# A change to a kernel

A Trainium2 kernel in raw Bass. Each change is traced through the code before it is run; then its result is given, and at the end why.

## The inputs

From the reference program:

~~~python
D_MODEL = 1024
BATCH = 1
SEQ = 1024
DEPTH = 2
N_MIXERS = 2
N_LAYERS_A = (DEPTH + 1) // 2
N_LAYERS_B = DEPTH // 2
CHUNK = 64
EPS = 1e-6
GDN_HEADS = 8
GDN_DK = 128
GDN_DV = 128
GDN_CONV = 4
GDN_QK = GDN_HEADS * GDN_DK
GDN_V = GDN_HEADS * GDN_DV
GDN_QKV = 2 * GDN_QK + GDN_V
GDN_IN = 2 * GDN_QK + 2 * GDN_V + 2 * GDN_HEADS
GLA_HEADS = 4
GLA_DK = D_MODEL // 2 // GLA_HEADS
GLA_DV = D_MODEL // GLA_HEADS
GLA_GATE_RANK = 16
GLA_TAU = 16.0
GLA_K = GLA_HEADS * GLA_DK
GLA_V = GLA_HEADS * GLA_DV
GLA_IN = 2 * GLA_K + 2 * GLA_V + GLA_GATE_RANK
D_FF = 2816
FFN_CONV = 3
kernel_name = "hybrid_gdn_gla_convglu_sandwich"
_drawn_inputs = setup_inputs
def setup_inputs(seed: int = 0) -> dict:
    key = jax.random.key(seed)
    ks = jax.random.split(key, 20)
    f32 = jnp.float32
    nrm = lambda k, shape, scale: jax.random.normal(k, shape, f32) * scale
    gain = lambda k, shape: 1.0 + 0.05 * jax.random.normal(k, shape, f32)
    dt = jnp.exp(jax.random.uniform(ks[4], (N_LAYERS_A, GDN_HEADS), f32,
                                    np.log(1e-3), np.log(1e-1)))
    return {
        "x": jax.random.normal(ks[0], (BATCH, SEQ, D_MODEL), f32),
        "gdn_w_in": nrm(ks[1], (N_LAYERS_A, D_MODEL, GDN_IN), D_MODEL ** -0.5),
        "gdn_conv_w": nrm(ks[2], (N_LAYERS_A, GDN_CONV, GDN_QKV), GDN_CONV ** -0.5),
        "gdn_a_log": jnp.log(jax.random.uniform(ks[3], (N_LAYERS_A, GDN_HEADS), f32, 1.0, 16.0)),
        "gdn_dt_bias": dt + jnp.log(-jnp.expm1(-dt)),
        "gdn_o_norm": gain(ks[5], (N_LAYERS_A, GDN_DV)),
        "gdn_w_out": nrm(ks[6], (N_LAYERS_A, GDN_V, D_MODEL), GDN_V ** -0.5),
        "gla_w_in": nrm(ks[7], (N_LAYERS_B, D_MODEL, GLA_IN), D_MODEL ** -0.5),
        "gla_w_gate_up": nrm(ks[8], (N_LAYERS_B, GLA_GATE_RANK, GLA_K), GLA_GATE_RANK ** -0.5),
        "gla_gate_bias": nrm(ks[9], (N_LAYERS_B, GLA_K), 0.1),
        "gla_o_norm": gain(ks[10], (N_LAYERS_B, GLA_DV)),
        "gla_w_out": nrm(ks[11], (N_LAYERS_B, GLA_V, D_MODEL), GLA_V ** -0.5),
        "mix_pre_norm": gain(ks[12], (DEPTH, D_MODEL)),
        "mix_post_norm": gain(ks[13], (DEPTH, D_MODEL)),
        "ffn_pre_norm": gain(ks[14], (DEPTH, D_MODEL)),
        "ffn_post_norm": gain(ks[15], (DEPTH, D_MODEL)),
        "ffn_w_up": nrm(ks[16], (DEPTH, D_MODEL, 2 * D_FF), D_MODEL ** -0.5),
        "ffn_conv_w": nrm(ks[17], (DEPTH, FFN_CONV, 2 * D_FF), FFN_CONV ** -0.5),
        "ffn_w_down": nrm(ks[18], (DEPTH, D_FF, D_MODEL), D_FF ** -0.5),
    }
def setup_inputs(seed=0):
    import zlib
    import numpy as np
    out = dict(_drawn_inputs(seed))
    spreads = {}
    factors = {}
    for name, (base, spread) in spreads.items():
        noise = np.random.default_rng([zlib.crc32(name.encode()), seed]).standard_normal(out[name].shape)
        drawn = base * np.exp(spread * noise) if base else spread * noise
        out[name] = __import__('jax').numpy.asarray(drawn.astype(out[name].dtype))
    for name, factor in factors.items():
        out[name] = (out[name] * factor).astype(out[name].dtype)
    return out
~~~

## The kernel

This version passes the check below. Parts that the changes do not touch are left out, as marked.

~~~python
# ... lines 1 to 3 stand in the diff
P = 128
T = 1024
D = 1024
KT = D // P
NT = T // P
HALF = 512
EPS = 1e-6
F32 = mybir.dt.float32
F32R = mybir.dt.float32r
# ... lines 13 to 16 left out
FT = D_FF // P
UP_TILES = 2 * FT
PAIR = 2
# ... lines 20 to 28 stand in the diff
def semaphores(nc, ctx, tag):
    made = []
    def sem(name):
        made.append(ctx.enter_context(nc.semaphore(tag + name)))
        return made[-1]
# ... lines 34 to 40 left out
def product3(pe, out, w_hi, w_lo, x_hi, x_lo, first, last):
    pe.matmul(out, w_hi, x_hi, start=first, stop=False)
    pe.matmul(out, w_hi, x_lo, start=False, stop=False)
    return pe.matmul(out, w_lo, x_hi, start=False, stop=last)
def ffn(nc, ctx, layer, w_up, conv_w, w_down, x_hi, x_lo, acc):
    sb, ps = buffers(nc, ctx)
    n_ = f"f{layer}_"
    sem = semaphores(nc, ctx, n_)
    raw = [sb(f"{n_}raw{i}", [P, D]) for i in range(RING)]
    w_hi = [sb(f"{n_}whi{i}", [P, D], F32R) for i in range(RING)]
    w_lo = [sb(f"{n_}wlo{i}", [P, D], F32R) for i in range(RING)]
# ... lines 52 to 63 left out
    s_conv = sem("conv_done")
# ... lines 65 to 69 left out
    s_free = sem("down_bank_free")
    def slot(c):
        return c % RING
    def turn(g, c):
        return 2 * g + c // RING
# ... lines 75 to 158 left out
        for half in range(2):
# ... lines 160 to 209 left out
        rows = slice(b // 2 * P, (b // 2 + 1) * P)
# ... lines 211 to 249 left out
def token_pass(nc, tag, consts, x_in, x_out, post_gain, pre_gain, x_hi, x_lo, acc=None, lead=None,
               mixed=None, w_out=None):
    ident, eps = consts["ident"], consts["eps"]
    ctx = ExitStack()
    with ctx:
        sb, ps = buffers(nc, ctx)
        n_ = tag + "_"
        sem = semaphores(nc, ctx, n_)
        def ring(name, shape, dt=F32, n=2):
            return [sb(f"{n_}{name}{i}", shape, dt) for i in range(n)]
        xt, xn, xs = (ring(x, [P, D]) for x in ("xt", "xn", "xs"))
        ss, std, rms = (ring(x, [P, 2]) for x in ("ss", "std", "rms"))
        post = sb(n_ + "post", [P, D])
        pre = sb(n_ + "pre", [P, D])
        turned = lead["turned"] if lead else [ps(f"{n_}turned{i}", [P, KT, P]) for i in range(2)]
        s_gain = sem("gains_loaded")
        s_xin = [sem(f"x_arrived{i}") for i in range(2)]
        s_xout = [sem(f"x_stored{i}") for i in range(2)]
        s_mstd = sem("m_deviation")
        s_post = sem("m_normed")
        s_xn = sem("x_updated")
        s_xstd = sem("x_deviation")
        s_xs = sem("x_normed")
        s_turn = sem("x_turned")
        s_xhi = sem("x_high")
        s_free = sem("turned_free")
# ... lines 276 to 287 left out
            s_ohi, s_olo = sem("mixed_high"), sem("mixed_low")
            s_m = sem("m_product_done")
# ... lines 290 to 294 left out
        def m_of(c, s):
            if w_out is not None:
                return m_ps[s][:, :]
            return acc[:, bass.ds(c, 1), :].rearrange("p a d -> p (a d)")
# ... lines 299 to 320 left out
            def load_x(c, s):
                sp.dma_start(xt[s][:, :], x_in[bass.ds(c, 1), :, :].rearrange("a p d -> p (a d)")) \
                    .then_inc(s_xin[s], 16)
# ... lines 324 to 326 left out
            def store(c, s):
                if x_out is not None:
                    sp.wait_ge(s_xn, c + 1)
                    sp.dma_start(x_out[bass.ds(c, 1), :, :].rearrange("a p d -> p (a d)"), xn[s][:, :]) \
                        .then_inc(s_xout[s], 16)
                else:
                    sp.wait_ge(s_xs, c + 1)
# ... lines 334 to 368 left out
            def m_deviation(i, s):
                if w_out is not None:
                    act.wait_ge(s_m, i * 2 + s + 1)
                if lead:
                    act.wait_ge(lead["added"], lead["added_before"] + 2 * (i * 2 + s + 1))
                if not first(i):
                    act.wait_ge(s_post, i * 2 + s - 1)
                act.activation(squares[:, :], m_of(i * 2 + s, s), ACT.Square, accum_out=ss[s][:, 0:1])
                act.drain()
                act.activation(std[s][:, 0:1], ss[s][:, 0:1], ACT.Sqrt, scale=1.0 / D,
                               bias=eps[:, 0:1]).then_inc(s_mstd, 1)
            def x_deviation(i, s):
                if post_gain is not None:
                    act.wait_ge(s_xn, i * 2 + s)
                else:
                    act.wait_ge(s_xin[1 - s], 16 * (i + s))
                act.activation(squares[:, :], updated[1 - s][:, :], ACT.Square, accum_out=ss[1 - s][:, 1:2])
                act.drain()
                act.activation(std[1 - s][:, 1:2], ss[1 - s][:, 1:2], ACT.Sqrt, scale=1.0 / D,
                               bias=eps[:, 0:1]).then_inc(s_xstd, 1)
# ... lines 389 to 488 left out
            def product(s, half, kt):
                cols = slice(half * HALF, (half + 1) * HALF)
                return product3(pe, m_ps[s][:, cols], o_hi[s][:, kt, :], o_lo[s][:, kt, :], w_hi[:, kt, cols],
                                w_lo[:, kt, cols], kt == 0, kt == KT - 1)
# ... lines 493 to 516 left out
    sb, _ = buffers(nc, ctx)
    ident = sb("ident", [P, P])
    upper = sb("upper", [P, P])
    ones = sb("ones", [P, P])
    eps = sb("eps", [P, 1])
# ... lines 522 to 546 left out
    return dict(ident=ident, upper=upper, ones=ones, eps=eps, masks=masks, ident_made=ident_made,
                masks_made=masks_made)
def first_pass(nc, consts, x_in, pre_gain, x_hi, x_lo):
    ident, eps = consts["ident"], consts["eps"]
    ctx = ExitStack()
    with ctx:
        sb, ps = buffers(nc, ctx)
        sem = semaphores(nc, ctx, "first_")
        RINGS = 4
        xt = [sb(f"first_xt{c}", [P, D]) for c in range(NT)]
        xs = [sb(f"first_xs{c}", [P, D]) for c in range(RINGS)]
        squares = sb("first_squares", [P, D])
        pre = sb("first_pre", [P, D])
        ss, std, rms = (sb(f"first_{x}", [P, NT]) for x in ("ss", "std", "rms"))
        turned = [ps(f"first_turned{i}", [P, KT, P]) for i in range(RINGS)]
        s_made = sem("identity_made")
        s_gain = sem("gain_loaded")
        s_x = [sem(f"x_arrived{c}") for c in range(NT)]
        s_std, s_xs = sem("x_deviation"), sem("x_normed")
        s_turn, s_hi, s_lo = sem("x_turned"), sem("x_high"), sem("x_low")
# ... lines 567 to 634 left out
B = 16
BLOCK8 = 136
JOINS = (4, 5, 6)
SLOTS = 2
def token_logits(pe, out, x_hi, x_lo, w_hi, w_lo):
    for half in range(2):
        t = slice(half * HALF, (half + 1) * HALF)
        for kt in range(KT):
            last = product3(pe, out[:, t], w_hi[:, kt, :], w_lo[:, kt, :], x_hi[:, kt, t], x_lo[:, kt, t],
                            kt == 0, kt == KT - 1)
    return last
def wide(column, n=P):
# ... lines 647 to 657 stand in the diff
        w_hi = [sb(f"g_whi{i}", [P, D], F32R) for i in range(SLOTS)]
        w_lo = [sb(f"g_wlo{i}", [P, D], F32R) for i in range(SLOTS)]
        pad = GDN_TAPS - 1
        u = [sb(f"g_u{i}", [P, pad + T]) for i in range(2)]
        taps = sb("g_taps", [P, 3 * H, GDN_TAPS])
        qT, kT, vT = (sb(f"g_{x}T", [P, T]) for x in "qkv")
        def chunks(name):
            return sb("g_" + name, [P, NT, P])
        kt = chunks("kt")
        kn = chunks("kn")
        kb = chunks("kb")
        vb = chunks("vb")
        decay = chunks("decay")
        from_start = chunks("fromstart")
        aT = chunks("aT")
        first = chunks("first")
        firstT = chunks("firstT")
        inv = chunks("inv")
        invT = chunks("invT")
        cT = chunks("cT")
        m1 = chunks("m1")
        attn = m1
        columns = sb("g_columns", [P, T])
        cumT = sb("g_cumT", [H * NT, P])
        wTn = chunks("wTn")
        qdT = chunks("qdT")
        on = chunks("on")
        zc = sb("g_zc", [P, T])
# ... lines 686 to 694 left out
        g_y, g_abs, g_den, g_log = (sb(f"g_gate{x}", [P, H, NT]) for x in ("y", "abs", "den", "log"))
        logitsT = m1[0:2 * H, :, :].rearrange("p c t -> p (c t)")
        chunk_decay = sb("g_cd", [P, NT])
        gain = sb("g_gain", [P, 1])
        ssk, stdk, rsk, ssq, stdq, rq = (sb(f"g_{x}", [P, NT]) for x in ("ssk", "stdk", "rsk", "ssq", "stdq", "rq"))
        factor = sb("g_factor", [P, NT])
# ... lines 701 to 706 stand in the diff
        lane_a = sb("g_lanea", [P, 2 * BLOCK8])
        lane_x = sb("g_lanex", [P, 2 * BLOCK8])
# ... lines 709 to 712 left out
        pa = ps("g_pa", [P, T])
        pm = ps("g_pm", [P, T])
        pt = ps("g_pt", [P, 2 * T])
# ... lines 716 to 721 left out
        def by_chunk(x, at=0):
# ... lines 723 to 732 left out
        s_a = sem("projection_half_done")
        s_u = sem("projection_half_evicted")
        s_conv, s_silu = sem("conv_done"), sem("conv_activated")
# ... lines 736 to 738 left out
        s_dm, s_dx = sem("decay_exponent_made"), sem("decay_exps_made")
# ... lines 740 to 745 left out
        s_ct, s_m1p, s_m1 = sem("coupling_made"), sem("coupling_product_done"), sem("coupling_product_copied")
        s_x, s_t = sem("join_products_done"), sem("blocks_joined")
        s_g, s_ap = sem("query_key_products_done"), sem("query_key_products_decayed")
        s_vtok, s_vb = sem("values_by_token_in_psum"), sem("values_scaled")
        s_kb, s_kn = sem("keys_decayed_from_start"), sem("keys_decayed_to_end")
        s_qd = sem("queries_decayed")
        s_w, s_wn = sem("w_product_done"), sem("w_copied")
        s_vnp, s_vn = sem("new_value_done"), sem("new_value_copied")
        s_kdp, s_state = sem("chunk_output_done"), sem("state_updated")
        s_oc, s_sqo = sem("output_copied"), sem("output_squares_made")
# ... lines 756 to 761 stand in the diff
            return isinstance(h, int) and h == H - 1
        def slot(k):
# ... lines 764 to 766 left out
        def halves(h, k, half):
            return 2 * (4 * h + k + 1) + half + 1
        block = ctx.enter_context(nc.Block())
        def heads(engine, body, after):
            body(0)
            with engine.Fori(1, H - 1) as h:
                body(h)
            body(H - 1)
            after(H)
        @block.sync
        def _(sp):
# ... lines 778 to 782 left out
            def store(h):
                sp.wait_ge(s_og, h + 1)
                sp.dma_start(mixed[bass.ds(h, 1), :, :].rearrange("a p t -> p (a t)"), zc[:, :]) \
                    .then_inc(s_ost, 16)
# ... lines 787 to 792 left out
            def load_columns(h):
                if not peeled(h):
                    sp.wait_ge(s_dx, 2 * h)
                sp.dma_start(columns[:, :], cum_rows[bass.ds(h, 1), :].partition_broadcast(P)).then_inc(s_col, 16)
            sp.wait_ge(s_cumT, 1)
            sp.dma_start(cum_rows.rearrange("h (c t) -> (h c) t", c=NT), cumT[:, :]).then_inc(s_rows, 16)
            sp.wait_ge(s_rows, 16)
            load_columns(0)
            def body(h):
                for k in (1, 2) if final(h) else (1, 2, 3, 4):
                    sp.wait_ge(s_lo, begun(h, k - SLOTS))
                    load(h, k)
                    if k == 1 and not final(h):
# ... lines 806 to 813 stand in the diff
                pool.memset(u[i][:, 0:pad], 0.0)
            pool.memset(lane_x[:, :], 0.0)
            pool.drain()
# ... lines 817 to 823 left out
            def coupling(h, n):
                if n:
                    pool.wait_ge(s_m1p, 2 * J * h + 2 * n)
# ... lines 827 to 846 left out
            def body(h):
# ... lines 848 to 856 left out
                coupling(h, 2)
                if not peeled(h):
                    pool.wait_ge(s_kdp, 8 * h)
# ... lines 860 to 869 stand in the diff
                s = slot(k)
                act.wait_ge(s_raw[s], 16 * (2 * h + (k + 1) // 2) + 16)
                if not (peeled(h) and k < 1):
                    act.wait_ge(s_a, halves(h, k - SLOTS, 1))
                act.activation(w_hi[s][:, :], raw[s][:, :], ACT.Copy).then_inc(s_hi, 1)
            def evict(h, k, half):
                cols = slice(half * HALF, (half + 1) * HALF)
                if k == 0 and not peeled(h):
                    act.wait_ge(s_g, h)
                act.wait_ge(s_a, halves(h, k, half))
                if k == 3 or (final(h) and k == 2):
                    if half == 0 and not peeled(h):
                        act.wait_ge(s_ost, 16 * h)
# ... lines 883 to 893 left out
            def decay_exps(h):
# ... lines 895 to 897 left out
                if not peeled(h):
                    act.wait_ge(s_qd, h)
                act.activation(from_start[:, :, :], by_chunk(columns), ACT.Exp).then_inc(s_dx, 1)
            def key_squares(h):
                act.wait_ge(s_ktok, h + 1)
                if not peeled(h):
                    act.wait_ge(s_ct, J * h)
                act.activation(aT[:, :, :], by_chunk(pm), ACT.Square).then_inc(s_ksq, 1)
                if not peeled(h):
                    act.wait_ge(s_kb, h)
                act.activation(kt[:, :, :], by_chunk(pm), ACT.Copy).then_inc(s_kc, 1)
# ... lines 909 to 916 stand in the diff
                              3: lambda: (evict(h, 0, 1), high(h, 2)),
                              5: lambda: evict(h, 1, 0),
                              6: lambda: silu(qT, 3 * h + 2)}
                for n in range(NT):
                    if scans:
                        act.wait_ge(s_vnp, 8 * (h - 1) + n + 1)
                        act.activation(vn[n % 2][:, :], pt[:, T:T + P], ACT.Copy).then_inc(s_vn, 1)
                    if n in beside:
                        beside[n]()
                if projects:
                    act.wait_ge(s_qtok, h + 1)
                    act.activation(wTn[:, :, :], by_chunk(pm), ACT.Square).then_inc(s_qsq, 1)
# ... lines 929 to 931 left out
            def output_copy(h):
                act.wait_ge(s_kdp, 8 * h + 8)
                act.activation(on[:, :, :], by_chunk(pt), ACT.Copy).then_inc(s_oc, 1)
                act.drain()
            def output_squares(h):
                act.activation(inv[:, :, :], on[:, :, :], ACT.Square).then_inc(s_sqo, 1)
            def output_deviation(h):
                act.wait_ge(s_sso, h + 1)
                act.activation(stdo[:, :], sso[:, :], ACT.Sqrt, scale=1.0 / P, bias=eps[:, 0:1]) \
                    .then_inc(s_stdo, 1)
            def output_norm(h):
                act.wait_ge(s_rso, h + 1)
                for c in range(NT):
                    ins = act.activation(on[:, c, :], on[:, c, :], ACT.Copy, scale=rso[:, c:c + 1])
                ins.then_inc(s_on, 1)
# ... lines 947 to 960 left out
            def prepare(h):
# ... lines 962 to 967 left out
                act.activation(stdq[:, :], ssq[:, :], ACT.Sqrt, bias=eps[:, 0:1]).then_inc(s_qstd, 1)
                if not peeled(h):
                    output_deviation(h - 1)
                    output_norm(h - 1)
# ... lines 972 to 982 stand in the diff
                act.wait_ge(s_w, h + 1)
                act.activation(wTn[:, :, :], by_chunk(pm), ACT.Copy, scale=-1.0).then_inc(s_wn, 1)
                if not final(h):
# ... lines 986 to 1003 left out
            act.activation(gate_hi[:, :, :], gate_raw[:, :, :], ACT.Copy).then_inc(s_gwhi, 1)
# ... lines 1005 to 1009 left out
            silu(kT, 1)
            decay_exps(0)
            key_squares(0)
            key_deviation(0)
# ... lines 1014 to 1021 stand in the diff
                w = taps[:, bass.ds(tap_row, 1), :]
                for n in some:
                    tap = pad - n
                    dve.drain()
                    if n == some[0]:
                        dve.wait_ge(s_u, landed)
# ... lines 1028 to 1165 left out
            def output_sums(h):
                dve.wait_ge(s_sqo, h + 1)
                dve.tensor_reduce(out=sso[:, :], in_=inv[:, :, :], axis=AX_X, op=ALU.add)
                dve.drain()
                dve.tensor_tensor(sso[:, :], sso[:, :], rq[:, :], ALU.mult)
                dve.drain()
                dve.tensor_tensor(sso[:, :], sso[:, :], rq[:, :], ALU.mult).then_inc(s_sso, 1)
            def output_norm(h):
                dve.wait_ge(s_stdo, h + 1)
                dve.reciprocal(rso[:, :], stdo[:, :])
                dve.drain()
                dve.tensor_tensor(rso[:, :], rso[:, :], rq[:, :], ALU.mult).then_inc(s_rso, 1)
            def output_gate(h):
                dve.wait_ge(s_oT, h + 1)
                dve.scalar_tensor_tensor(out=zc[:, :], in0=pm[:, :], scalar=gain[:, 0:1], in1=zc[:, :],
                                         op0=ALU.mult, op1=ALU.mult).then_inc(s_og, 1)
# ... lines 1182 to 1228 left out
            def make_gates():
# ... lines 1230 to 1255 left out
                dve.tensor_copy(g_y[:, :, :], cum_ps.rearrange("p (h c) -> p h c", h=H)).then_inc(s_cum, 1)
                dve.drain()
                dve.tensor_tensor(g_abs[:, :, :], total_ps.rearrange("p (h c) -> p h c", h=H),
                                  gates[:, :, G_CUM, :], ALU.subtract).then_inc(s_gr, 1)
# ... lines 1260 to 1265 left out
            conv(kT, u[0], 1, halves(0, -1, 1), range(GDN_TAPS))
            key_chain(0)
# ... lines 1268 to 1275 stand in the diff
                for n in some:
                    if final(h) and n >= 24:
                        return
                    k, half, part = n // 8, n // 4 % 2, n % 4
                    s = slot(k)
                    cols = slice(half * HALF, (half + 1) * HALF)
                    if part == 0:
                        pe.wait_ge(s_lo, begun(h, k))
                        if not (peeled(h) and n < 0):
                            pe.wait_ge(s_u, halves(h, k, half) - 2)
# ... lines 1286 to 1313 left out
            def turn(source):
                for c in range(NT):
                    last = pe.transpose(by_chunk(pm)[:, c, :], source[:, c, :], ident[:, :])
                return last
# ... lines 1318 to 1449 left out
            def scan(h):
                for c in range(NT):
                    scan_value(h - 1, c)
                    fill(h, 2 * c)
                    scan_output(h - 1, c)
                    if c == NT - 1:
                        queries_by_token(h)
                    fill(h, 2 * c + 1)
            def body(h):
                if peeled(h):
                    first_scan()
                else:
# ... lines 1462 to 1471 stand in the diff
GLA_DV = 256
GLA_RANK = 16
GLA_TILES = 6
GLA_TAU = 16.0
def gla(nc, consts, w_in, w_small, w_up, bias, o_gain, x_hi, x_lo, mixed):
    ident, eps, masks = consts["ident"], consts["eps"], consts["masks"]
# ... lines 1478 to 1481 left out
    ctx = ExitStack()
    with ctx:
        sb, ps = buffers(nc, ctx)
        sem = semaphores(nc, ctx, "l_")
        H = GLA_HEADS
        raw = [sb(f"l_raw{i}", [P, D]) for i in range(SLOTS)]
        w_hi = [sb(f"l_whi{i}", [P, D], F32R) for i in range(SLOTS)]
        w_lo = [sb(f"l_wlo{i}", [P, D], F32R) for i in range(SLOTS)]
# ... lines 1490 to 1496 left out
        keep = sb("l_keep", [P, NT, P])
        qT, kT, bh, attn, tmp, qd, kd = (sb("l_" + x, [P, T]) for x in ("qT", "kT", "bh", "attn", "tmp", "qd", "kd"))
        vT, r, rc, og, ex = ([sb(f"l_{x}{i}", [P, T]) for i in range(2)] for x in ("vT", "r", "rc", "og", "ex"))
        y, absolute = ex
        kt = sb("l_kt", [P, NT, P])
        v = sb("l_v", [P, NT, GLA_DV])
        on = sb("l_on", [P, NT, GLA_DV])
# ... lines 1504 to 1506 left out
        gain = sb("l_gain", [P, 2])
        pa = ps("l_pa", [P, T])
        pm = ps("l_pm", [P, T])
        pt = ps("l_pt", [P, 2 * T])
# ... lines 1511 to 1516 left out
        s_lraw, s_lhi, s_llo = sem("gate_w_raw"), sem("gate_w_high"), sem("gate_w_low")
# ... lines 1518 to 1521 left out
        s_a, s_u = sem("projection_half_done"), sem("projection_half_evicted")
# ... lines 1523 to 1530 left out
        s_kdp, s_o, s_state = sem("state_product_done"), sem("chunk_output_done"), sem("state_updated")
        s_sqo, s_sso, s_stdo = sem("output_squares_made"), sem("output_squares_summed"), sem("output_deviation")
        s_on, s_oT, s_og, s_ost = sem("output_normed"), sem("output_turned"), sem("output_gated"), sem("output_stored")
# ... lines 1534 to 1536 left out
        def heads(engine, body, after):
            body(0)
            with engine.Fori(1, H) as h:
                body(h)
            after(H)
# ... lines 1542 to 1546 left out
            def store(h):
                for j in range(2):
                    sp.wait_ge(s_og, 2 * h + j + 1)
                    sp.dma_start(mixed[bass.ds(2 * h + j, 1), :, :].rearrange("a p t -> p (a t)"), og[j][:, :]) \
                        .then_inc(s_ost, 16)
# ... lines 1552 to 1606 left out
            def output_squares(h):
                act.wait_ge(s_o, 8 * h + 8)
                act.activation(on[:, :, :], pt[:, :].rearrange("p (c d) -> p c d", c=NT), ACT.Square) \
                    .then_inc(s_sqo, 1)
            def output_deviation(h):
                act.wait_ge(s_sso, h + 1)
                act.activation(stdo[:, :], sso[:, :], ACT.Sqrt, scale=1.0 / GLA_DV, bias=eps[:, 0:1]) \
                    .then_inc(s_stdo, 1)
# ... lines 1615 to 1714 left out
            def output_sums(h):
                dve.wait_ge(s_sqo, h + 1)
                dve.tensor_reduce(out=sso[:, :], in_=on[:, :, :], axis=AX_X, op=ALU.add).then_inc(s_sso, 1)
            def output_norm(h):
                dve.wait_ge(s_stdo, h + 1)
                dve.reciprocal(rso[:, :], stdo[:, :])
                dve.drain()
                dve.tensor_tensor(on[:, :, :], pt[:, :].rearrange("p (c d) -> p c d", c=NT),
                                  wide(rso[:, :], GLA_DV), ALU.mult).then_inc(s_on, 1)
            def output_gate(h):
                dve.wait_ge(s_rc, h + 1)
                if not (isinstance(h, int) and h == 0):
                    dve.wait_ge(s_ost, 32 * h)
                dve.wait_ge(s_oT, h + 1)
                for j in range(2):
                    dve.scalar_tensor_tensor(out=og[j][:, :], in0=pt[:, j * T:(j + 1) * T], scalar=gain[:, j:j + 1],
                                             in1=rc[j][:, :], op0=ALU.mult, op1=ALU.mult).then_inc(s_og, 1)
# ... lines 1732 to 1788 left out
            def after(h):
                for c in range(NT - 1):
                    update_state(h - 1, c)
                output_sums(h - 1)
                output_norm(h - 1)
                output_gate(h - 1)
            heads(dve, body, after)
        @block.tensor
        def _(pe):
# ... lines 1798 to 1831 left out
            def turn(out, source):
                for c in range(NT):
                    last = pe.transpose(out[:, c, :], source[:, c, :], ident[:, :])
                return last
# ... lines 1836 to 1897 left out
            def body(h):
                project(h)
                prepare(h)
            def after(h):
                for n in range(NT):
                    scan_chunk(h - 1, n)
                output_turn(h - 1)
            pe.wait_ge(s_llo, 1)
            token_logits(pe, lowT_ps, x_hi, x_lo, low_hi, low_lo).then_inc(s_lowTp, 1)
            heads(pe, body, after)
def build_program(nc, x, gdn_w_in, gdn_w_gates, gdn_conv_w, gdn_a_log, gdn_dt_bias, gdn_o_gain, gdn_w_out,
                  gla_w_in, gla_w_low, gla_w_up, gla_bias, gla_o_gain, gla_w_out, mix_pre, mix_post, ffn_pre,
                  ffn_post, ffn_w_up, ffn_conv_w, ffn_w_down, out):
    x_mid = [nc.dram_tensor(f"x_mid{i}", (NT, P, D), F32, kind="Internal").ap() for i in range(3)]
    mixed = nc.dram_tensor("mixed", (KT, P, T), F32, kind="Internal").ap()
# ... lines 1913 to 1921 stand in the diff
                    lead = ffn(nc, stack, layer, ffn_w_up, ffn_conv_w, ffn_w_down, x_hi, x_lo, acc)
# ... lines 1923 to 1932 stand in the diff
                   mixed=mixed, w_out=gla_w_out)
        feed_forward(1, x_mid[2], out, None)
def kernel(**inputs):
    import numpy as np
    import concourse.bacc as bacc
# ... lines 1938 to 1960 left out
        "gdn_w_in": gdn_tiles,
# ... lines 1962 to 1989 left out
~~~

## The check

Each version is built for the chip and then run in the instruction-level simulator with its race detector on. The run must end, and the outputs must be finite and agree with the reference within bounds. A version can fail by a data race, a semaphore race, a deadlock, NaN or inf, wrong values, a read of memory that it has not written, or a refusal by the build. The simulator fills memory that was never written with NaN and refuses most reads of bytes that still belong to an earlier tile.

## Change 1, to the kernel above

~~~diff
--- before.py
+++ after.py
@@ -1,3 +1,4 @@
+import math
 from contextlib import ExitStack
 import concourse.bass as bass
 from concourse import mybir
@@ -20,9 +21,12 @@
 GROUPS = FT // PAIR
 FFN_TAPS = 3
 RING = 3
-def buffers(nc, ctx):
+def buffers(nc, ctx, home=None):
     def sb(name, shape, dt=F32):
-        return ctx.enter_context(nc.sbuf_tensor(name, shape, dt))
+        made = ctx.enter_context(nc.sbuf_tensor(name, shape, dt))
+        if home is not None:
+            home[made.name] = nc.sbuf_base - 4 * math.prod(shape[1:])
+        return made
     def ps(name, shape, dt=F32):
         return ctx.enter_context(nc.psum_tensor(name, shape, dt))
     return sb, ps
@@ -647,11 +651,226 @@
     return column.unsqueeze(2).to_broadcast([P, column.shape[1], n])
 def each(mask, n=NT):
     return mask.unsqueeze(1).to_broadcast([mask.shape[0], n, mask.shape[1]])
-def gdn(nc, consts, w_in, w_gates, conv_w, a_log, dt_bias, o_gain, x_hi, x_lo, mixed, cum_rows):
+def placed(nc, name, shape, dtype, offset):
+    return nc.alloc_sbuf_tensor_at(name, shape, dtype, offset=offset)
+def flat(x):
+    return x[:, :, :].rearrange("p c t -> p (c t)")
+def mixer_tail(nc, sem, eps, ident, w_out, mixed, x_in, x_out, post_gain, pre_gain, x_hi, x_lo, x_raw, early, w_hi, w_lo, w_raw,
+               acc, rows, scratch, part_ps, late_ps, turned):
+    E = len(acc)
+    ss, std, rms = scratch
+    xt, xn, xs = (rows[2 * n:2 * n + 2] for n in range(3))
+    post, pre = rows[6:8]
+    s_wraw = [sem(f"out_w_raw{n}") for n in range(KT)]
+    s_whi, s_wlo = sem("out_w_high"), sem("out_w_low")
+    s_oraw = [sem(f"mixed_arrived{n}") for n in range(NT)]
+    s_ohi, s_olo = sem("mixed_high"), sem("mixed_low")
+    s_part, s_kept = sem("early_part_done"), sem("early_part_kept")
+    s_lhi, s_llo = sem("last_mixed_high"), sem("last_mixed_low")
+    s_m, s_add = sem("m_product_done"), sem("m_parts_added")
+    s_gain = sem("gains_loaded")
+    s_xin, s_xout = ([sem(f"{x}{n}") for n in range(2)] for x in ("x_arrived", "x_stored"))
+    s_mstd, s_post, s_xn = sem("m_deviation"), sem("m_normed"), sem("x_updated")
+    s_xstd, s_xs, s_turn, s_xhi, s_free = (sem(x) for x in ("x_deviation", "x_normed", "x_turned", "x_high",
+                                                            "turned_free"))
+    def tokens(t):
+        return slice(t * P, (t + 1) * P)
+    def halves(half):
+        return slice(half * HALF, (half + 1) * HALF)
+    def m_ps(t):
+        return part_ps if t >= E and (t - E) % 2 == 0 else late_ps
+    def m_of(t):
+        return acc[t] if t < E else m_ps(t)[:, :]
+    class Sync:
+        @staticmethod
+        def weight(sp, kt):
+            sp.dma_start(w_raw[kt][:, :], w_out[kt]).then_inc(s_wraw[kt], 16)
+        @staticmethod
+        def mixed_tile(sp, t):
+            sp.dma_start(x_raw[:, 0:early, tokens(t)],
+                         mixed[0:early, :, tokens(t)].rearrange("k p t -> p k t")).then_inc(s_oraw[t], 16)
+        @staticmethod
+        def load_x(sp, t):
+            sp.dma_start(xt[t % 2], x_in[t]).then_inc(s_xin[t % 2], 16)
+        @staticmethod
+        def passes(sp):
+            sp.dma_start(post, post_gain.partition_broadcast(P)).then_inc(s_gain, 16)
+            Sync.load_x(sp, 0)
+            sp.dma_start(pre, pre_gain.partition_broadcast(P)).then_inc(s_gain, 16)
+            for t in range(NT):
+                if t >= 1:
+                    sp.wait_ge(s_xn, t)
+                    sp.dma_start(x_out[t - 1], xn[(t - 1) % 2]).then_inc(s_xout[(t - 1) % 2], 16)
+                if t + 1 < NT:
+                    Sync.load_x(sp, t + 1)
+            sp.wait_ge(s_xn, NT)
+            sp.dma_start(x_out[NT - 1], xn[(NT - 1) % 2]).then_inc(s_xout[(NT - 1) % 2], 16)
+            for n in range(2):
+                sp.wait_ge(s_xout[n], 16 * (NT // 2))
+    class Scalar:
+        @staticmethod
+        def weight(act, kt):
+            act.wait_ge(s_wraw[kt], 16)
+            act.activation(w_hi[kt][:, :], w_raw[kt][:, :], ACT.Copy).then_inc(s_whi, 1)
+        @staticmethod
+        def mixed_tile(act, t):
+            act.wait_ge(s_oraw[t], 16)
+            act.activation(x_hi[:, 0:early, tokens(t)], x_raw[:, 0:early, tokens(t)], ACT.Copy) \
+                .then_inc(s_ohi, 1)
+        @staticmethod
+        def keep(act, t, half):
+            act.wait_ge(s_part, 2 * t + half + 1)
+            act.activation(acc[t][:, halves(half)], part_ps[:, halves(half)], ACT.Copy).then_inc(s_kept, 1)
+        @staticmethod
+        def last_high(act, source, kt, half):
+            act.activation(x_hi[:, kt, halves(half)], source[:, halves(half)], ACT.Copy).then_inc(s_lhi, 1)
+        @staticmethod
+        def passes(act):
+            def m_deviation(t):
+                act.wait_ge(*((s_add, 2 * t + 2) if t < E else (s_m, t + 1)))
+                if t >= 2:
+                    act.wait_ge(s_xout[t % 2], 16 * (t // 2))
+                act.activation(xn[t % 2], m_of(t), ACT.Square, accum_out=ss[:, t:t + 1])
+                act.drain()
+                act.activation(std[:, t:t + 1], ss[:, t:t + 1], ACT.Sqrt, scale=1.0 / D,
+                               bias=eps[:, 0:1]).then_inc(s_mstd, 1)
+            def x_deviation(t):
+                act.wait_ge(s_xn, t + 1)
+                act.activation(xs[t % 2], xn[t % 2], ACT.Square, accum_out=ss[:, NT + t:NT + t + 1])
+                act.drain()
+                act.activation(std[:, NT + t:NT + t + 1], ss[:, NT + t:NT + t + 1], ACT.Sqrt, scale=1.0 / D,
+                               bias=eps[:, 0:1]).then_inc(s_xstd, 1)
+            def x_high(t):
+                act.wait_ge(s_turn, t + 1)
+                act.activation(x_hi[:, :, tokens(t)], turned[t % 2], ACT.Copy).then_inc(s_xhi, 1)
+            for t in range(NT + 2):
+                if t < NT:
+                    m_deviation(t)
+                if 0 <= t - 1 < NT:
+                    x_deviation(t - 1)
+                if t >= 2:
+                    x_high(t - 2)
+    class Pool:
+        @staticmethod
+        def weight(pool, kt):
+            pool.wait_ge(s_whi, kt + 1)
+            pool.tensor_tensor(w_lo[kt][:, :], w_raw[kt][:, :], w_hi[kt][:, :].bitcast(F32), ALU.subtract) \
+                .then_inc(s_wlo, 1)
+        @staticmethod
+        def mixed_tile(pool, t):
+            pool.wait_ge(s_ohi, t + 1)
+            lo, raw, hi = (x[:, 0:early, tokens(t)] for x in (x_lo, x_raw, x_hi))
+            pool.tensor_tensor(lo, raw, hi.bitcast(F32), ALU.subtract).then_inc(s_olo, 1)
+        @staticmethod
+        def passes(pool):
+            for t in range(NT):
+                pool.wait_ge(s_post, t + 1)
+                pool.wait_ge(s_xin[t % 2], 16 * (t // 2) + 16)
+                pool.tensor_tensor(xn[t % 2], xn[t % 2], xt[t % 2], ALU.add).then_inc(s_xn, 1)
+    class Vector:
+        @staticmethod
+        def last_low(dve, source, kt, half, count):
+            dve.wait_ge(s_lhi, count)
+            dve.tensor_tensor(x_lo[:, kt, halves(half)], source[:, halves(half)],
+                              x_hi[:, kt, halves(half)].bitcast(F32), ALU.subtract).then_inc(s_llo, 1)
+        @staticmethod
+        def passes(dve):
+            def add(t):
+                dve.wait_ge(s_m, t + 1)
+                for half in range(2):
+                    dve.tensor_tensor(acc[t][:, halves(half)], late_ps[:, halves(half)], acc[t][:, halves(half)],
+                                      ALU.add).then_inc(s_add, 1)
+            def m_normed(t):
+                dve.wait_ge(s_mstd, t + 1)
+                dve.reciprocal(rms[:, t:t + 1], std[:, t:t + 1])
+                dve.drain()
+                dve.scalar_tensor_tensor(out=xn[t % 2], in0=m_of(t), scalar=rms[:, t:t + 1], in1=post,
+                                         op0=ALU.mult, op1=ALU.mult).then_inc(s_post, 1)
+            def x_normed(t):
+                dve.wait_ge(s_xstd, t + 1)
+                dve.reciprocal(rms[:, NT + t:NT + t + 1], std[:, NT + t:NT + t + 1])
+                dve.drain()
+                dve.scalar_tensor_tensor(out=xs[t % 2], in0=xn[t % 2], scalar=rms[:, NT + t:NT + t + 1], in1=pre,
+                                         op0=ALU.mult, op1=ALU.mult).then_inc(s_xs, 1)
+            def x_low(t):
+                dve.wait_ge(s_xhi, t + 1)
+                dve.tensor_tensor(x_lo[:, :, tokens(t)], turned[t % 2], x_hi[:, :, tokens(t)].bitcast(F32),
+                                  ALU.subtract).then_inc(s_free, 1)
+            dve.wait_ge(s_kept, 2 * E)
+            add(0)
+            dve.wait_ge(s_gain, 32)
+            for t in range(NT + 2):
+                if t + 1 < E:
+                    add(t + 1)
+                if t < NT:
+                    m_normed(t)
+                if 0 <= t - 1 < NT:
+                    x_normed(t - 1)
+                if t >= 2:
+                    x_low(t - 2)
+    class Tensor:
+        units = early * 2 * (E + 1)
+        @staticmethod
+        def product(pe, out, t, half, kt, first, last):
+            return product3(pe, out[:, halves(half)], x_hi[:, kt, tokens(t)], x_lo[:, kt, tokens(t)],
+                            w_hi[kt][:, halves(half)], w_lo[kt][:, halves(half)], first, last)
+        @staticmethod
+        def parts(pe, some):
+            for n in some:
+                t, half, kt = n // (2 * early), n // early % 2, n % early
+                if t == 0 and half == 0:
+                    pe.wait_ge(s_wlo, kt + 1)
+                if kt == 0:
+                    pe.wait_ge(s_olo, t + 1)
+                    if t:
+                        pe.wait_ge(s_kept, 2 * t - 1 + half)
+                last = Tensor.product(pe, part_ps, t, half, kt, kt == 0, t < E and kt == early - 1)
+                if t < E and kt == early - 1:
+                    last.then_inc(s_part, 1)
+        @staticmethod
+        def late(pe, t, half):
+            for kt in range(early, KT):
+                last = Tensor.product(pe, m_ps(t), t, half, kt, t < E and kt == early, kt == KT - 1)
+            if half:
+                last.then_inc(s_m, 1)
+        @staticmethod
+        def passes(pe):
+            def turn(t):
+                pe.wait_ge(s_xs, t + 1)
+                if t >= 2:
+                    pe.wait_ge(s_free, t - 1)
+                for kt in range(KT):
+                    last = pe.transpose(turned[t % 2][:, kt, :], xs[t % 2][:, kt * P:(kt + 1) * P], ident[:, :])
+                last.then_inc(s_turn, 1)
+            pe.wait_ge(s_wlo, KT)
+            for t in range(E + 1):
+                pe.wait_ge(s_llo, (KT - early) * (1 if t < NT // 2 else 2))
+                if 1 <= t < E:
+                    pe.wait_ge(s_add, 2 * t)
+                for half in range(2):
+                    Tensor.late(pe, t, half)
+            turns = iter(range(NT))
+            for t in range(E + 1, NT):
+                pe.wait_ge(s_olo, t + 1)
+                if t == E + 1:
+                    pe.wait_ge(s_add, 2 * E)
+                else:
+                    pe.wait_ge(s_post, t - 1)
+                for half in range(2):
+                    for kt in range(early):
+                        Tensor.product(pe, m_ps(t), t, half, kt, kt == 0, False)
+                    Tensor.late(pe, t, half)
+                    turn(next(turns))
+            for t in turns:
+                turn(t)
+    return Sync, Scalar, Pool, Vector, Tensor
+def gdn(nc, consts, w_in, w_gates, conv_w, a_log, dt_bias, o_gain, x_hi, x_lo, x_raw, mixed, cum_rows, w_out, x_in, x_out,
+        post_gain, pre_gain):
     ident, upper, ones, eps = consts["ident"], consts["upper"], consts["ones"], consts["eps"]
     ctx = ExitStack()
     with ctx:
-        sb, ps = buffers(nc, ctx)
+        home = {}
+        sb, ps = buffers(nc, ctx, home)
         sem = semaphores(nc, ctx, "g_")
         H = GDN_HEADS
         raw = [sb(f"g_raw{i}", [P, D]) for i in range(SLOTS)]
@@ -701,6 +920,7 @@
         factor_end = sb("g_factorend", [P, NT])
         sso, stdo, rso = (sb(f"g_{x}", [P, NT]) for x in ("sso", "stdo", "rso"))
         masks = consts["masks"]
+        scratch = [sb(f"g_{x}", [P, 2 * NT]) for x in ("ss", "std", "rms")]
         near = sb("g_near", [P, NT, 2 * B])
         wide_row = sb("g_widerow", [P, 4 * B * B // 2])
         rowsT = sb("g_rowsT", [P, 4 * B * B // 2])
@@ -756,6 +976,19 @@
         s_sso, s_stdo = sem("output_squares_summed"), sem("output_deviation")
         s_on, s_oT, s_og, s_ost = sem("output_normed"), sem("output_turned"), sem("output_gated"), sem("output_stored")
         J = len(JOINS)
+        L = H - 1
+        homes = ((raw[0], w_hi[0]), (w_lo[0], columns), (u[1], first), (firstT, from_start), (u[0], raw[1]),
+                 (w_hi[1], w_lo[1]), (cT, aT), (kT, qT))
+        out_lo = [placed(nc, f"g_outlo{n}", [P, D], F32R, home[lo.name]) for n, (lo, _) in enumerate(homes)]
+        out_raw = [placed(nc, f"g_outraw{n}", [P, D], F32, home[lo.name]) for n, (lo, _) in enumerate(homes)]
+        out_hi = [placed(nc, f"g_outhi{n}", [P, D], F32R, home[hi.name]) for n, (_, hi) in enumerate(homes)]
+        kept = [vT[:, :], flat(kt), flat(decay), flat(kb)]
+        rows = [flat(x) for x in (invT, vb, wTn, m1, inv, on, kn, qdT)]
+        tail = mixer_tail(nc, sem, eps, ident, w_out, mixed, x_in, x_out, post_gain, pre_gain, x_hi, x_lo, x_raw, L,
+                          out_hi, out_lo, out_raw, kept, rows, scratch, pa, pt[:, 0:T],
+                          [pm[:, :].rearrange("p (k t) -> p k t", k=KT),
+                           pt[:, T:2 * T].rearrange("p (k t) -> p k t", k=KT)])
+        SyncTail, ScalarTail, PoolTail, VectorTail, TensorTail = tail
         def peeled(h):
             return isinstance(h, int) and h == 0
         def final(h):
@@ -806,8 +1039,27 @@
                         load_columns(h + 1)
                 if not peeled(h):
                     store(h - 1)
-            heads(sp, body, lambda h: store(h - 1))
-            sp.wait_ge(s_ost, 16 * H)
+            def after(h):
+                free = [((s_a, halves(L, 1, 1)),), ((s_dx, 2 * H),), ((s_conv, 3 * L + 2),),
+                        ((s_t, 2 * J * L + 2), (s_qd, H)), ((s_conv, 3 * L + 3), (s_a, halves(L, 2, 1)))]
+                for kt_, waits in enumerate(free):
+                    for s, count in waits:
+                        sp.wait_ge(s, count)
+                    SyncTail.weight(sp, kt_)
+                sp.wait_ge(s_ost, 16 * L)
+                SyncTail.mixed_tile(sp, 0)
+                SyncTail.weight(sp, 5)
+                sp.wait_ge(s_m1p, 2 * J * H)
+                SyncTail.weight(sp, 6)
+                SyncTail.mixed_tile(sp, 1)
+                sp.wait_ge(s_g, H)
+                SyncTail.weight(sp, 7)
+                for t in range(2, NT):
+                    SyncTail.mixed_tile(sp, t)
+                sp.wait_ge(s_kdp, 8 * H)
+                sp.wait_ge(s_oT, H)
+                SyncTail.passes(sp)
+            heads(sp, body, after)
         @block.gpsimd
         def _(pool):
             for i in range(2):
@@ -860,10 +1112,23 @@
                 pool.wait_ge(s_fac, h + 1)
                 pool.tensor_tensor(kn[:, :, :], kt[:, :, :], wide(factor_end[:, :]), ALU.mult).then_inc(s_kn, 1)
                 pool.wait_ge(s_kc, h + 1)
+                if final(h):
+                    PoolTail.weight(pool, 0)
                 pool.tensor_tensor(kb[:, :, :], kt[:, :, :], wide(hg[:, G_CUM_EXP, :]), ALU.mult).then_inc(s_kb, 1)
                 if not final(h):
                     split(h, 4)
-            heads(pool, body, lambda h: None)
+            def after(h):
+                for kt_ in range(1, 5):
+                    PoolTail.weight(pool, kt_)
+                PoolTail.mixed_tile(pool, 0)
+                PoolTail.weight(pool, 5)
+                PoolTail.weight(pool, 6)
+                PoolTail.mixed_tile(pool, 1)
+                PoolTail.weight(pool, 7)
+                for t in range(2, NT):
+                    PoolTail.mixed_tile(pool, t)
+                PoolTail.passes(pool)
+            heads(pool, body, after)
         @block.scalar
         def _(act):
             def high(h, k):
@@ -909,8 +1174,16 @@
             def key_deviation(h):
                 act.wait_ge(s_kss, h + 1)
                 act.activation(stdk[:, :], ssk[:, :], ACT.Sqrt, bias=eps[:, 0:1]).then_inc(s_kstd, 1)
+            def tail_beside():
+                return {0: lambda: ScalarTail.weight(act, 5),
+                        1: lambda: (ScalarTail.weight(act, 6), ScalarTail.mixed_tile(act, 1)),
+                        2: lambda: (ScalarTail.weight(act, 7), ScalarTail.mixed_tile(act, 2)),
+                        3: lambda: ScalarTail.keep(act, 0, 0),
+                        4: lambda: (ScalarTail.keep(act, 0, 1), ScalarTail.mixed_tile(act, 3)),
+                        5: lambda: (ScalarTail.keep(act, 1, 0), ScalarTail.mixed_tile(act, 4)),
+                        6: lambda: ScalarTail.keep(act, 1, 1)}
             def scan(h, projects, scans):
-                beside = {}
+                beside = {} if projects else tail_beside()
                 if projects:
                     beside = {0: lambda: high(h, 1),
                               1: lambda: evict(h, 0, 0),
@@ -972,11 +1245,19 @@
                 evict(h, 2, 0)
                 m1_copies(h, 1)
                 silu(vT, 3 * h + 3)
+                if final(h):
+                    ScalarTail.weight(act, 0)
+                    ScalarTail.weight(act, 1)
                 m1_copies(h, 2)
                 evict(h, 2, 1)
                 if not final(h):
                     high(h, 4)
+                else:
+                    for kt_ in range(2, 5):
+                        ScalarTail.weight(act, kt_)
                 scale_values(h)
+                if final(h):
+                    ScalarTail.mixed_tile(act, 0)
                 if not final(h):
                     evict(h, 3, 0)
                     silu(kT, 3 * h + 4)
@@ -1014,8 +1295,25 @@
             def body(h):
                 scan(h, True, not peeled(h))
                 prepare(h)
-            heads(act, body, lambda h: (scan(h, False, True), output_copy(h - 1), output_squares(h - 1), output_deviation(h - 1),
-                                        output_norm(h - 1)))
+            def after(h):
+                scan(h, False, True)
+                output_copy(h - 1)
+                output_squares(h - 1)
+                ScalarTail.keep(act, 2, 0)
+                output_deviation(h - 1)
+                output_norm(h - 1)
+                ScalarTail.mixed_tile(act, 5)
+                ScalarTail.keep(act, 2, 1)
+                ScalarTail.mixed_tile(act, 6)
+                ScalarTail.keep(act, 3, 0)
+                for half in range(2):
+                    act.wait_ge(s_og, h + half)
+                    ScalarTail.last_high(act, zc, L, half)
+                    if half == 0:
+                        ScalarTail.keep(act, 3, 1)
+                ScalarTail.mixed_tile(act, 7)
+                ScalarTail.passes(act)
+            heads(act, body, after)
         @block.vector
         def _(dve):
             def conv(x, source, tap_row, landed, some):
@@ -1268,8 +1566,20 @@
             def body(h):
                 scan(h, True, not peeled(h))
                 prepare(h)
-            heads(dve, body, lambda h: (scan(h, False, True), output_sums(h - 1), output_norm(h - 1),
-                                        output_gate(h - 1)))
+            def after(h):
+                scan(h, False, True)
+                output_sums(h - 1)
+                output_norm(h - 1)
+                dve.wait_ge(s_oT, h)
+                for half in range(2):
+                    at = slice(half * HALF, (half + 1) * HALF)
+                    dve.scalar_tensor_tensor(out=zc[:, at], in0=pm[:, at], scalar=gain[:, 0:1], in1=zc[:, at],
+                                             op0=ALU.mult, op1=ALU.mult).then_inc(s_og, 1)
+                dve.drain()
+                for half in range(2):
+                    VectorTail.last_low(dve, zc, L, half, half + 1)
+                VectorTail.passes(dve)
+            heads(dve, body, after)
         @block.tensor
         def _(pe):
             def fill(h, *some):
@@ -1462,10 +1772,20 @@
                     scan(h)
                 prepare(h)
             def after(h):
+                pe.wait_ge(s_u, halves(L, 2, 1))
                 for n in range(NT):
                     scan_value(h - 1, n)
+                    if n:
+                        TensorTail.parts(pe, range(4 * n - 4, 4 * n - 2))
                     scan_output(h - 1, n)
+                    if n:
+                        TensorTail.parts(pe, range(4 * n - 2, 4 * n))
+                done = 4 * NT - 4
+                pe.wait_ge(s_oc, h)
+                TensorTail.parts(pe, range(done, done + 14))
                 output_turn(h - 1)
+                TensorTail.parts(pe, range(done + 14, TensorTail.units))
+                TensorTail.passes(pe)
             heads(pe, body, after)
 GLA_HEADS = 4
 GLA_DK = 128
@@ -1913,9 +2233,11 @@
     cum_rows = nc.dram_tensor("cum_rows", (GDN_HEADS, T), F32, kind="Internal").ap()
     with ExitStack() as ctx:
         consts = constants(nc, ctx)
-        sb, _ = buffers(nc, ctx)
+        home = {}
+        sb, _ = buffers(nc, ctx, home)
         x_hi = sb("x_hi", [P, KT, T], F32R)
         x_lo = sb("x_lo", [P, KT, T], F32R)
+        x_raw = placed(nc, "x_raw", [P, KT, T], F32, home[x_lo.name])
         def feed_forward(layer, x_in, x_out, pre_gain):
             with nc.sbuf_tensor(f"acc{layer}", [P, NT, D], F32) as acc:
                 with ExitStack() as stack:
@@ -1923,10 +2245,8 @@
                     token_pass(nc, f"after_ffn{layer}", consts, x_in, x_out, ffn_post[layer:layer + 1, :],
                                pre_gain, x_hi, x_lo, acc=acc, lead=lead)
         first_pass(nc, consts, x, mix_pre[0:1, :], x_hi, x_lo)
-        gdn(nc, consts, gdn_w_in, gdn_w_gates, gdn_conv_w, gdn_a_log, gdn_dt_bias, gdn_o_gain, x_hi, x_lo, mixed,
-            cum_rows)
-        token_pass(nc, "after_gdn", consts, x, x_mid[0], mix_post[0:1, :], ffn_pre[0:1, :], x_hi, x_lo,
-                   mixed=mixed, w_out=gdn_w_out)
+        gdn(nc, consts, gdn_w_in, gdn_w_gates, gdn_conv_w, gdn_a_log, gdn_dt_bias, gdn_o_gain, x_hi, x_lo, x_raw,
+            mixed, cum_rows, gdn_w_out, x, x_mid[0], mix_post[0:1, :], ffn_pre[0:1, :])
         feed_forward(0, x_mid[0], x_mid[1], mix_pre[1:2, :])
         gla(nc, consts, gla_w_in, gla_w_low, gla_w_up, gla_bias, gla_o_gain, x_hi, x_lo, mixed)
         token_pass(nc, "after_gla", consts, x_mid[1], x_mid[2], mix_post[1:2, :], ffn_pre[1:2, :], x_hi, x_lo,
~~~

### Trace

1. Hunks in order.
 - `buffers` gains `home`, recording `nc.sbuf_base` minus the tile's bytes; `math` is imported.
 - `mixer_tail` is new: semaphores, weight splits, early products in `part_ps`, keeps into `acc`, late products, token passes.
 - `gdn` adds three [P,16] scratch tiles and aliased tiles `out_lo`, `out_raw`, `out_hi` over `homes`.
 - Sync: `after(h)` loads eight weights and eight mixed tiles, then passes.
 - Pool: `weight(pool, 0)` in the final body, and an `after`.
 - Scalar: `tail_beside` inside `scan`, weights 0 to 4 in the final `prepare`, and an `after`.
 - Vector: output gate in halves, `last_low`, passes.
 - Tensor: `parts` between scan steps, then passes.
 - `build_program`: `x_raw` over `x_lo`; the separate `after_gdn` pass goes.

2. Does `home` give a usable address? A [P,1024] tile takes 4096 bytes, and `u` takes 4108, so a placed 4096-byte tile stays inside even if the allocator pads the end by some bytes. `x_lo` takes 32768 and so does `x_raw`. Offsets stay multiples of 4, which meets the Trainium skill's SBUF rule on operand alignment. Allocator padding itself is not printed; nothing printed contradicts the arithmetic.

3. Aliased writes: `out_raw[n]` and `out_lo[n]` share bytes. Pool subtracts `w_hi` from `w_raw` in place, elementwise, after `s_whi`, which follows the DMA by `s_wraw`. Each address is read before its own result replaces it. The same holds for `x_raw`/`x_lo`.

4. Is `x_lo` free when `mixed_tile` overwrites it? Sync first waits `(s_a, halves(L, 2, 1))` in the fifth entry of `free`; the final head skips units `n >= 24`, so that is the last projection half. `s_ost` at 16*7 covers the seven stored heads. Both close it.

5. Are `raw[0]`, `w_hi[0]`, `w_lo[0]` free at `halves(L, 1, 1)`? `slot` is left out. The waits suit k=1 in slot 0 and k=2 in slot 1, with pair 5 (`w_hi[1]`, `w_lo[1]`) coming after `halves(L, 2, 1)`. The mapping itself cannot be confirmed.

6. PSUM: `pa` 2 banks, `pm` 2, `pt` 4, eight in all as before. `part_ps` is `pa`, and PE waits `s_u` for the last eviction before `parts`. `late_ps` is `pt[:, 0:T]`, first used after `s_oc`, hence after the output copy. `turned` takes `pm` and `pt[:, T:2T]`, written after `s_xs`, which follows the gate on the vector queue by its chain of waits.

7. Accumulation in `part_ps`: early = L = 7, E = 4, units = 7*2*5 = 70. For t=4 (units 56 to 69) `last` is False, and `late` continues with `first` False on kt=7 because `m_ps(4)` is `part_ps`. Halves lie in separate banks, so one `first` does not clear the other.

8. Now the interleaving of PE and ACT. `t, half, kt = n // 14, n // 7 % 2, n % 7`. `s_part` rises when `kt == 6` and t < 4: at units 6, 13, 20, 27, 34, 41, 48, 55. `keep(t, half)` waits `2 * t + half + 1`, so keep(0,0) needs unit 6, keep(0,1) unit 13, keep(1,0) unit 20, keep(1,1) unit 27.

9. PE placement in `after`: at scan step n, `range(4n-4, 4n-2)` stands between `scan_value` and `scan_output`, and `range(4n-2, 4n)` follows `scan_output`.
 - n=2: 4,5 then 6,7.
 - n=4: 12,13 then 14,15.
 - n=6: 20,21 then 22,23.
 - n=7: 24,25 then 26,27.
 So unit 27 comes after `scan_output(h - 1, 7)`.

10. ACT placement: in each n of `scan(8, False, True)` the `vn` copy (waiting `s_vnp`, raising `s_vn`) comes first, then `beside[n]()`. keep(0,0) stands at n=3, keep(0,1) at n=4, keep(1,0) at n=5, keep(1,1) at n=6.

11. Trips by hand.
 - ACT n=3: keep(0,0) needs unit 6, issued at PE step 2. Met.
 - ACT n=4: keep(0,1) needs unit 13, before `scan_output(4)` at PE step 4. Unit 14 needs `s_kept` ≥ 1, given at n=3. Met.
 - ACT n=5: keep(1,0) needs unit 20, after `scan_value(6)`. By then ACT has copied `vn` 5, so `scan_output(5)` can run, the state can be updated by another engine, and `scan_value(6)` can run. Unit 20 itself needs no `vn` 6. Met, though it stalls.
 - ACT n=6: keep(1,1) needs unit 27, after `scan_output(7)`.

12. Does `scan_output(7)` need anything ACT issues after n=6? `act.activation(vn[n % 2][:, :], pt[:, T:T + P], ACT.Copy).then_inc(s_vn, 1)` for n=7 is the copy of the last new value to SBUF. The body of `scan_output` is left out, but PE takes operands from SBUF and cannot read PSUM, by the Trainium skill's PSUM page. The last chunk's output has no later PE step than `scan_output(7)`, as `output_copy` waits `s_kdp` at 8*h+8 and `after` holds no other product of the scan. So it consumes `vn` 7 and must wait for that copy's `s_vn`.

13. The cycle: ACT at n=6 waits `s_part` ≥ 4. The fourth rise is unit 27, behind `scan_output(7)` on PE. That waits the eighth `s_vn` of this head, which ACT issues only at n=7, behind the wait. The PSUM page calls the ScalarE queue strict FIFO and has MATMULs start in program order, so neither can pass. Could another place raise `s_part`? Only `Tensor.parts` does, and the first 26 units give exactly three. The suspicion stands.

14. Remaining places. `s_og`: `act.wait_ge(s_og, h + half)` with h=8 needs 8 and 9; seven earlier heads plus two halves give 9, so it agrees. Later keeps: keep(2,0) needs unit 34, inside 28 to 41, and comes after `output_copy`; this agrees with PE waiting `s_oc`. GpSimd's operands are all SBUF.

15. Weighing: the slot mapping and some left-out waits are uncertain, and a race there is possible but not shown. The cycle of step 13 holds on every schedule and lies in the first tail scan, before any output of this layer. The forecast is that the run stops with ACT on `s_part` and PE on `s_vn`.

Verdict before the run: it deadlocks (chance of passing: 4 in 100).

### Result

The version deadlocked.

~~~text
DeadlockException: Deadlock detected!
simulate(): machine quiescent with 28 timeline(s) still parked — deadlock:
  core 0 I-1192: parked on SemWait { wait: SyncWait { sync_type: semaphore, id: 207, ant_name: Some("g_early_part_done"), wait_mode: sem_ge_imm, wait_value: Some(4), wait_reg: None }, receive_overhead_ns: 8 }
  core 0 I-1981: parked on SemWait { wait: SyncWait { sync_type: semaphore, id: 180, ant_name: Some("g_output_squares_made"), wait_mode: sem_ge_imm, wait_value: Some(8), wait_reg: None }, receive_overhead_ns: 7 }
  core 0 I-3571: parked on SemWait { wait: SyncWait { sync_type: semaphore, id: 176, ant_name: Some("g_new_value_copied"), wait_mode: sem_ge_imm, wait_value: Some(64), wait_reg: None }, receive_overhead_ns: 29 }
[cut]
~~~

## Trying a fix

Step 13 found it: ACT's I-1192 waits `g_early_part_done` at 4, the keep(1, 1) of n=6, while PE's I-3571 waits `g_new_value_copied` at 64, the copy of n=7. I-1981's wait on `g_output_squares_made` follows from it. The other timelines are cut.

~~~diff
--- before.py
+++ after.py
@@ -1182,5 +1182,5 @@
                         4: lambda: (ScalarTail.keep(act, 0, 1), ScalarTail.mixed_tile(act, 3)),
                         5: lambda: (ScalarTail.keep(act, 1, 0), ScalarTail.mixed_tile(act, 4)),
-                        6: lambda: ScalarTail.keep(act, 1, 1)}
+                        7: lambda: ScalarTail.keep(act, 1, 1)}
             def scan(h, projects, scans):
                 beside = {} if projects else tail_beside()
~~~

At n=7 the eighth copy precedes `keep(1, 1)`, so `scan_output` 7 and unit 27 can run. Unit 28 needs only three keeps, and the wait on `s_oc` before it is met after this keep, so no new cycle appears. The later keeps and turns recount cleanly. The risk is a race that the deadlock hid, in the aliased weight tiles whose last readers are left out, or in the passes not yet reached. Chance of passing: 77 in 100.

The patched version failed with a data race.

~~~text
RaceCondition: Single-core race (core 0)
WRITE(g_wTn) without proper synchronization with prior op READ(g_wTn) which is DVE instruction #673, but this WRITE is only synchronized with DVE instructions through #669.
Prior Instruction I-2020 : DVE TensorScalarPtr out=[dt.float32@g_inv_set:[[1024, 128], [1, 1024]]] in=[dt.float32@g_wTn_set:[[1024, 128], [1, 1024]], dt.float32@g_rms_set+8:[[16, 128], [1, 1]], dt.float32@g_qdT_set:[[1024, 128], [1, 1024]]] op0=AluOpType.mult reverse0=False op1=AluOpType.mult reverse1=False apply_transpose=False is_tensor_scalar_addr=False is_scalar_tensor_tensor=True is_tensor_tensor_scan=False negate_second_output=False  update:S[g_x_normed]++1
[cut]
~~~

### A second try, on top of the first

The first deadlock is gone; a race that it hid now shows. I-2020 has `rms` column 8 as scalar, so it is `x_normed(0)`, reading `xn[0]`, the tile `g_wTn`. The writer is cut, but #669 fits the second half of `add(2)`: with drains uncounted, `m_normed(1)` takes #670 and #671 and `x_normed(0)` #672 and #673. So the write is the Square of `m_deviation(2)`, which waits `s_add` at 6 and `s_xout[0]` at 16. The store behind `s_xout` needs `s_xn`, not `x_normed`. The change's use of `xn[t % 2]` as the dump for squares set it off. ACT must wait until `x_normed(t - 2)` has read, `s_xs` at t - 1. Every t from 2 lacks it; the dump in `xs` is covered by `x_high`'s wait on `s_turn`.

~~~diff
--- before.py
+++ after.py
@@ -731,4 +731,5 @@
                 if t >= 2:
                     act.wait_ge(s_xout[t % 2], 16 * (t // 2))
+                    act.wait_ge(s_xs, t - 1)
                 act.activation(xn[t % 2], m_of(t), ACT.Square, accum_out=ss[:, t:t + 1])
                 act.drain()
~~~

`s_xs` at t - 1 is raised by `x_normed(t - 2)` itself, so its read precedes the write. No cycle follows: that instruction stands in the vector loop's trip t - 1 and needs `x_deviation(t - 2)`, which ACT issues in its own trip t - 1, before the new wait. Only DVE raises `s_xs`, in order. Recounting the waits on `xt`, `xs`, `turned` and the PSUM halves shows none missing; left-out readers of aliased tiles remain a small risk. Chance of passing: 88 in 100.

The patched version passed the check.

Both faults are cured. The first edit got the run past the deadlock, and with the second the check passed; the patched version was not run on a chip. `keep(1, 1)` now comes one trip later, and the Square of `m_deviation(t)` can no longer overlap `x_normed(t - 2)`. A separate dump tile, as `token_pass` has in `squares`, would keep that overlap at the cost of space. Left-out readers of the aliased tiles got no proof beyond this pass.

## Why change 1 failed

The deciding rule is program order on each queue: ScalarE's queue is strict FIFO and MATMULs start in program order, as step 13 has it. Before the change `beside` was empty in the last `scan`, so in that loop ScalarE waited only for new values. A chip would hang too (not run).

The second fault turns on another rule. By the Trainium skill's architecture overview, engines synchronize only through semaphores, so a write over bytes that another engine reads needs a wait for an increment raised by that read or ordered after it. An increment from an earlier instruction of the reader's queue does not cover it. The `token_pass` that the change replaces wrote its squares to `squares`, apart from the tile that VectorE normed.

The trace in hindsight. Steps 8 to 13 decided the deadlock and hold.

Step 12 rested on the left-out body of `scan_output`; the parked wait for the eighth copy settles it. The pass of the patched version found nothing against step 5's slot mapping or step 2's allocator arithmetic, but it prints neither.

The trace missed the second fault. Step 1 lists the token passes, and step 6 follows their PSUM banks, but no step asks who may still read `xn[t % 2]` when `m_deviation(t)` overwrites it. Step 15 allowed for a race only in the slot mapping and the left-out waits, while this one stands in printed lines. The deadlock came first and hid it.

To carry over. When work is interleaved into two engines' loops by hand, number each unit and list, for every wait, the loop trip in which the awaited unit is issued and what that unit's queue must pass first. Then list, for every tile that is written again, its last reader on each other engine and the wait that covers that read.
